# A change to a kernel

A Trainium2 kernel in raw Bass. Each change is traced through the code before it is run; then its result is given, and at the end why.

## The inputs

From the reference program:

~~~python
D_MODEL = 1024
BATCH = 1
SEQ = 256
DEPTH = 1
EPS = 1e-6
NEG_INF = -1e30
FORCE_BONUS = 1e4
NSA_HEADS = 8
NSA_KV_GROUPS = 2
NSA_HPG = NSA_HEADS // NSA_KV_GROUPS
NSA_HEAD_DIM = 64
CMP_BLOCK = 32
CMP_STRIDE = 16
CMP_HIDDEN = 128
SEL_BLOCK = 64
SEL_TOPK = 16
N_LOCAL_FORCED = 2
WINDOW = 512
SEL_Q_CHUNK = 64
Q_BLOCK = 128
MLA_HEADS = 8
MLA_Q_LORA = 256
MLA_KV_LORA = 128
MLA_NOPE_DIM = 64
MLA_ROPE_DIM = 32
MLA_V_DIM = 64
ROPE_THETA = 10000.0
PEER_HEADS = 8
PEER_N_KEYS = 128
PEER_N_EXPERTS = PEER_N_KEYS * PEER_N_KEYS
PEER_QUERY_DIM = 256
PEER_TOPK = 16
PEER_TOKEN_CHUNK = 256
NSA_Q_W = NSA_HEADS * NSA_HEAD_DIM
NSA_KV_W = NSA_KV_GROUPS * NSA_HEAD_DIM
NSA_GATE_W = 3 * NSA_HEADS
MLA_OUT_W = MLA_HEADS * MLA_V_DIM
IN_SPLITS = (NSA_Q_W, NSA_KV_W, NSA_KV_W, NSA_KV_W, NSA_KV_W, NSA_KV_W, NSA_KV_W, NSA_GATE_W,
             MLA_Q_LORA, MLA_KV_LORA, MLA_ROPE_DIM, D_MODEL, D_MODEL)
IN_WIDTH = sum(IN_SPLITS)
~~~

The reference program's inputs, by name, type and shape:

~~~text
x: float32 [1, 256, 1024]
positions: int32 [1, 256]
norm1_g: float32 [1, 1024]
w_in: float32 [1, 1024, 3768]
nsa_cmp_pos_k: float32 [1, 32, 64]
nsa_cmp_w1_k: float32 [1, 2048, 128]
nsa_cmp_w2_k: float32 [1, 128, 64]
nsa_cmp_pos_v: float32 [1, 32, 64]
nsa_cmp_w1_v: float32 [1, 2048, 128]
nsa_cmp_w2_v: float32 [1, 128, 64]
mla_q_norm_g: float32 [1, 256]
mla_kv_norm_g: float32 [1, 128]
mla_w_uq: float32 [1, 256, 768]
mla_w_ukv: float32 [1, 128, 1024]
w_branch_nsa: float32 [1, 512, 1024]
w_branch_mla: float32 [1, 512, 1024]
w_out: float32 [1, 1024, 1024]
norm2_g: float32 [1, 1024]
peer_w_query: float32 [1, 1024, 2048]
peer_sub_keys_1: float32 [1, 128, 128]
peer_sub_keys_2: float32 [1, 128, 128]
peer_expert_down: float32 [1, 16384, 1024]
peer_expert_up: float32 [1, 16384, 1024]
norm_f_g: float32 [1024]
~~~

## The kernel

This version passes the check below. Parts that the changes do not touch are left out, as marked.

~~~python
from contextlib import ExitStack
import numpy as np
import concourse.bass as bass
from concourse import mybir
F32 = mybir.dt.float32
U32 = mybir.dt.uint32
I32 = mybir.dt.int32
ALU = mybir.AluOpType
ACT = mybir.ActivationFunctionType
AXX = mybir.AxisListType.X
P = 128
DM = 1024
TOK = 256
NT = TOK // P
KC = DM // P
HD = 64
NH = 8
NCMP = TOK // 16
ROPE = 32
QKW = HD + ROPE
# ... lines 21 to 24 left out
LOWEST = -3e38
# ... lines 26 to 28 left out
SLOTS = TOP
STEPS = 2 * NH
LAST = STEPS - 1
# ... lines 32 to 41 left out
CHUNKS = [(C_CQ, MLA_W), (C_KCMP, 512), (C_KWIN, 280), (0, 512)] + [(C_GN + 512 * c, 512) for c in range(4)]
CHUNK_UNITS = (2, 7, 10, 14, 16, 18, 20, 22)
class Steps:
    def __init__(self, eng, sem):
        self.eng, self.sem, self.n, self.turn = eng, sem, 0, 0
# ... lines 47 to 55 left out
def bc(ap, dims):
    return bass.AP(ap.tensor, ap.offset, [list(ap.ap[0])] + [list(d) for d in dims])
# ... lines 58 to 66 left out
def block_program(nc, a, out):
    ctx = ExitStack()
    with ctx:
        def sb(name, words, dt=F32):
            return ctx.enter_context(nc.sbuf_tensor(name, [P, words], dt))
        def sem(name):
            return ctx.enter_context(nc.semaphore(name))
        region_q = sb("region_q", 16384)
        region_w = sb("region_w", 16384)
# ... lines 76 to 89 left out
        banks = [ctx.enter_context(nc.psum_tensor(f"bank{i}", [P, 512], F32)) for i in range(4)]
# ... lines 91 to 93 left out
        def view(t, at, *dims):
            n = int(np.prod(dims))
            v = t[:, at:at + n]
            if len(dims) == 2:
                return v.rearrange("p (a b) -> p a b", a=dims[0])
            if len(dims) == 3:
                return v.rearrange("p (a b c) -> p a b c", a=dims[0], b=dims[1])
            return v
        xs = view(x_sb, 0, 2, 1024)
        gt = view(gates, 0, 2, 2048)
        xTv = view(xT, 0, 8, 256)
        gfb = view(xT, 0, 1024)
        oTv = view(oT, 0, 8, 256)
        win = [view(region_q, 4096 * b, 4096) for b in range(2)]
        def chunk(c):
            return win[c % 2][:, 0:8 * CHUNKS[c][1]].rearrange("p (k n) -> p k n", k=KC)
        at = [8192]
        def in_q(*dims):
            v = view(region_q, at[0], *dims)
            at[0] += int(np.prod(dims))
            return v
        biasN = in_q(NH, 384)
# ... lines 116 to 123 left out
        assert at[0] <= 16384
        wq = view(region_q, 0, KC, 2048)
        wbn = view(region_w, 0, 4, 1024)
        wbm = view(region_w, 4096, 4, 1024)
        wo = view(region_w, 8192, KC, 1024)
        at[0] = 4096
        def in_w(*dims):
            v = view(region_w, at[0], *dims)
            at[0] += int(np.prod(dims))
            return v
        w_uqn = in_w(2, NH, HD)
        mlaT = in_w(3, 256)
        rope = in_w(2, 12, 32)
        w_uk = in_w(NH, HD)
        w_uq, w_ukv = view(region_w, 0, 2, NH * QKW), view(region_w, 2 * NH * QKW, NH, 2 * HD)
        w1 = [in_w(16, P) for _ in range(2)]
# ... lines 140 to 153 stand in the diff
        at[0] = 0
        def in_b(*dims):
            v = view(pool_bd, at[0], *dims)
            at[0] += int(np.prod(dims))
            return v
# ... lines 159 to 168 stand in the diff
        biasC = sb("biasC", 256)
        maskC = sb("maskC", 32)
        blkmask = sb("blkmask", 8)
        PTc = sb("PTc", 256)
        coef = sb("coef", 64)
        sums = sb("sums", 56)
        mxs = sb("mxs", 8)
        assert at[0] <= 6400, at[0]
        at[0] = 0
        q_tok = in_b(256)
        q_T = in_b(256)
        top_v = in_b(2, TOP)
        top_if = in_b(2, TOP)
        scrap = in_b(256)
        cand = in_b(256)
        scrap2 = in_b(256)
        hot = in_b(512)
        ts_v = in_b(TOP)
        ab_f = in_b(2, TOP)
        r12 = in_b(2, TOP)
        soft = [in_b(TOP) for _ in range(2)]
        hdn = [in_b(TOP) for _ in range(2)]
        gel = in_b(3, TOP)
        cof = [in_b(TOP) for _ in range(2)]
        diag = in_b(DIAGS, P)
        d_stat = in_b(16)
        assert at[0] <= 5376
        top_i = sb("top_i", 32, U32)
        pos_i = sb("pos_i", 16, U32)
        ab_i = sb("ab_i", 32, U32)
        chosen = [sb(f"chosen{b}", TOP, U32) for b in range(PICKS)]
        pos_i32 = sb("pos_i32", 2, I32)
        x_in = [sem(f"x_in{t}") for t in range(2)]
# ... lines 202 to 213 stand in the diff
        ssq = [sem(f"ssq_x{t}") for t in range(2)]
        xn_ready = sem("xn_ready")
        xt_mm, xt_cp = sem("xt_mm"), sem("xt_cp")
        a_mm, a_cp = sem("a_mm"), sem("a_cp")
        ssq_mla, mla_scaled = sem("ssq_mla"), sem("mla_scaled")
        mt_mm, mt_cp = sem("mt_mm"), sem("mt_cp")
        j_mm = sem("j_mm")
        j_act, j_dve = sem("j_act"), sem("j_dve")
        ang_ready, trig_ready = sem("ang_ready"), sem("trig_ready")
        roped = sem("roped")
        pe_mm, pe_cp = sem("pe_mm"), sem("pe_cp")
        blk_ready = sem("blk_ready")
# ... lines 226 to 229 left out
        s_mm, s_max, p_ready = sem("s_mm"), sem("s_max"), sem("p_ready")
# ... lines 231 to 242 left out
        dn_used, up_used = sem("dn_used"), sem("up_used")
        poly_ready, tanh_ready, cof_ready, diag_ready = (sem(n) for n in ("poly_ready", "tanh_ready", "cof_ready", "diag_ready"))
        xn_in = sem("xn_in")
        hy_ready, ssq3, out_ready, out_sem = sem("hy_ready"), sem("ssq3"), sem("out_ready"), sem("out_sem")
        half_used, hg_ready, out_act = sem("half_used"), sem("hg_ready"), sem("out_act")
        own_dve, own_act, own_pool = sem("own_dve"), sem("own_act"), sem("own_pool")
# ... lines 249 to 256 stand in the diff
            return min(GATE_MM, GATE_PRE + (GATE_MM - GATE_PRE) * (n + 1) // (len(UNITS) + 1))
        def gate_tanh(act, v):
            c, t = v // 2, v % 2
            act.wait_ge(a_mm, 14 + v + 1)
            act.activation(gt[:, t, 512 * c:512 * (c + 1)], banks[6 + v % 2][:, :], ACT.Tanh, scale=0.5).then_inc(a_cp, 1)
        def view_trig_in(v):
# ... lines 263 to 273 left out
        def tile_of(s):
            return s // NH
        def expert_bank(s, half):
            return 2 * tile_of(s) + half
        w_in = a["w_in"]
        tok_rows = [slice(t * P, (t + 1) * P) for t in range(2)]
# ... lines 280 to 288 left out
        cols = [slice(half * 512, (half + 1) * 512) for half in range(2)]
        def up_row(n, at=slice(0, DM)):
            low, slot, _ = up_place(n)
            return ring_dn[slot][:, at] if low else ring_up[:, slot, at]
# ... lines 293 to 295 left out
        block = ctx.enter_context(nc.Block())
        @block.sync
        def _(sp):
            def load_chunk(c):
                c0, n = CHUNKS[c]
                if c == 0:
# ... lines 302 to 309 stand in the diff
                pairs = chunk(c).rearrange("p k (j g c) -> p k j g c", j=4, g=2)
                for g in range(2):
                    for k in range(KC):
                        sp.dma_start(pairs[:, k, :, g, :], w_in[k * P:(k + 1) * P, 256 * g:256 * (g + 1)].rearrange(
                            "p (j c) -> p j c", j=4)).then_inc(win_q_in, 16)
            for t in range(2):
# ... lines 316 to 323 stand in the diff
                sp.dma_start(w2kd[:, c * HD:(c + 1) * HD], a["w2k"]).then_inc(cmp_w_in, 16)
            sp.dma_start(w2v, a["w2v"]).then_inc(cmp_w_in, 16)
            load_chunk(2)
            for v in range(2):
                sp.wait_ge(a_cp, 3 + v)
                for g in range(2):
                    rows = slice(g * HD, (g + 1) * HD)
                    sp.dma_start(kk[v][g][0:HD, :], kvc[v][rows, :]).then_inc(kk_in, 16)
                    sp.dma_start(kk[v][g][HD:P, 0:TOK - 1], kvc[v][rows, 1:TOK]).then_inc(kk_in, 16)
            load_chunk(3)
            for c in range(4, 8):
# ... lines 335 to 346 stand in the diff
            sp.dma_start(wq[:, :, 0:512], query_columns[:, :, 0:512]).then_inc(wq01_in, 16)
            sp.dma_start(wq[:, :, 512:2048], query_columns[:, :, 512:2048]).then_inc(wq_in, 16)
            sp.wait_ge(wo_mm, 4)
            sp.dma_start(gfb, a["norm_f_g"].rearrange("(o n) -> o n", o=1).broadcast_to([P, DM])).then_inc(gf_in, 16)
            sp.wait_ge(out_ready, 1)
            sp.dma_start(out[tok_rows[0], :], xs[:, 0, :]).then_inc(out_sem, 16)
            for half in range(2):
                sp.wait_ge((out_ready, out_act)[half], (2, 1)[half])
                sp.dma_start(out[tok_rows[1], cols[half]], out1(half)).then_inc(out_sem, 16)
            sp.wait_ge(out_sem, 48)
        @block.gpsimd
        def _(pool):
# ... lines 359 to 364 left out
            def rstd(dst, src, n):
                own.link(pool.tensor_scalar(out=dst, in0=src, scalar1=1.0 / n, scalar2=EPS, op0=ALU.mult, op1=ALU.add))
                return pool.tensor_tensor(out=dst, in0=dst, in1=stat[:, 63:64], op=ALU.pow)
# ... lines 368 to 389 left out
            for h in range(NH - 1, -1, -1):
                own.link(pool.tensor_scalar(out=biasN[:, h, :], in0=biasN[:, 0, :], scalar1=-(2.0 ** -(h + 1)), scalar2=None, op0=ALU.mult))
                for t in range(2):
                    span = biasN[:, h, t * P:t * P + (t + 1) * P]
                    pool.affine_select(out=span, in_=span, compare_op=ALU.is_ge, fill=NEG, base=t * P,
                                       pattern=[[-1, (t + 1) * P]], channel_multiplier=1).then_inc(mask_ready, 1)
                if h == 3:
                    for t in range(2):
# ... lines 398 to 403 stand in the diff
                own.link(pool.affine_select(out=span, in_=span, compare_op=ALU.is_ge, fill=0.0, base=t * P - 31,
                                            pattern=[[-16, 16]], channel_multiplier=1))
                own.link(pool.iota(biasC[:, t * P:t * P + 16], [[-16, 16]], base=t * P - 31, channel_multiplier=1,
                                   allow_small_or_imprecise_dtypes=True))
                for h in range(NH - 1, -1, -1):
                    span = biasC[:, t * P + h * 16:t * P + (h + 1) * 16]
# ... lines 410 to 428 left out
            def gather(row, arrived, table, k, s):
                pool.indirect_dma_start(
                    out=row, out_offset=None, in_=table,
                    in_offset=bass.IndirectOffsetOnAxis(ap=chosen[s % PICKS][:, k:k + 1], axis=0)).then_inc(arrived, 16)
# ... lines 433 to 486 left out
        def _(act):
            own = Steps(act, own_act)
            def copy(out_, in_, scale=1.0):
                return act.activation(out_, in_, ACT.Copy, scale=scale)
# ... lines 491 to 496 left out
            for n, name in enumerate(("sub_keys_1", "sub_keys_2")):
                act.dma_start(sk_in[:, n * P:(n + 1) * P], a[name]).then_inc(sk_sem, 16)
            for v, name in enumerate(("pos_k", "pos_v")):
                for half in range(2):
                    act.dma_start(pos_row[half * HD:(half + 1) * HD, v, :],
                                   a[name].rearrange("(l h) d -> h d l", h=2)[half], allow_slow_non_contiguous=True).then_inc(pos_in, 16)
            def a_unit(u, dst, cols=None, scale=1.0):
                act.wait_ge(a_mm, u + 1)
                w = cols or dst.shape[-1]
                return copy(dst, banks[6 + u % 2][:, 0:w], scale)
# ... lines 507 to 509 left out
            for t in range(2):
                act.activation(rope[:, t, 0:8, :], mla_tok[:, t, 0:256].rearrange("p (a b) -> p a b", a=8), ACT.Square,
                               accum_out=stat[:, 4 + 2 * t:5 + 2 * t]).then_inc(ssq_mla, 1)
                act.activation(rope[:, t, 8:12, :], mla_tok[:, t, 256:384].rearrange("p (a b) -> p a b", a=4), ACT.Square,
                               accum_out=stat[:, 5 + 2 * t:6 + 2 * t]).then_inc(ssq_mla, 1)
            a_unit(2, kvc[0]).then_inc(a_cp, 1)
            a_unit(3, kvc[1]).then_inc(a_cp, 1)
            a_unit(4, keyT[0]).then_inc(a_cp, 1)
            for t in range(2):
                a_unit(5 + t, val[0][:, t, :]).then_inc(a_cp, 1)
            a_unit(7, keyT[1]).then_inc(a_cp, 1)
            for t in range(2):
                a_unit(8 + t, val[1][:, t, :], P)
                act.activation(nsag[:, t * 24:(t + 1) * 24], banks[6 + (8 + t) % 2][:, P:P + 24], ACT.Tanh, scale=0.5).then_inc(a_cp, 1)
            act.wait_ge(ang_ready, 1)
            act.activation(trig[:, :, :, :], view_trig_in(ang), ACT.Sin).then_inc(trig_ready, 1)
# ... lines 526 to 544 stand in the diff
            act.wait_ge(kc_mm, 2)
            act.wait_ge(const_ready, 1)
            copy(kcT[0:HD, 0:16], banks[2][0:HD, 0:16])
            copy(kcT[HD:P, 16:32], banks[2][HD:P, 16:32]).then_inc(kc_cp, 1)
            for t in range(2):
                act.wait_ge(sc_max, t + 1)
# ... lines 551 to 553 left out
            for n, (kind, t, j) in enumerate(UNITS):
# ... lines 555 to 557 left out
                K = (t + 1) * P
                for e, h in enumerate(heads(kind, j)):
                    at_sum = (n // 4) * 8 + h
                    act.activation(P_sb[n % 2][:, e, 0:K], S_sb[n % 2][:, e, 0:K], ACT.Exp,
                                   bias=mxs[:, 4 * (n % 2) + 2 + e:4 * (n % 2) + 3 + e],
                                   accum_out=sums[:, at_sum:at_sum + 1]).then_inc(p_ready, 1)
                while KC * (done + 1) <= gate_upto(n - 1):
# ... lines 565 to 569 left out
            for b in range(4):
                act.wait_ge(ot_mm, b + 1)
                t, part = b % 2, b // 2
                copy(oTv[:, 4 * part:4 * part + 4, tok_rows[t]], banks[b][:, :].rearrange("p (a b) -> p a b", a=4)).then_inc(ot_cp, 1)
            def mergedT_copy(t):
                for half in range(2):
                    act.wait_ge(mg_mm, 2 * t + half + 1)
                    copy(xTv[:, 4 * half:4 * half + 4, tok_rows[t]],
# ... lines 578 to 583 left out
            def scaledT_copy(t):
                act.wait_ge(g2_in, 16)
                for half in range(2):
                    act.wait_ge(xt2_mm, 2 * t + half + 1)
                    for k in range(4):
                        last = copy(oTv[:, 4 * half + k, tok_rows[t]], banks[xt2_bank(t, half)][:, k * P:(k + 1) * P],
                                    g2c[:, 4 * half + k:4 * half + k + 1])
                    last.then_inc(xt2_cp, 1)
            def back_copy():
                for half in range(2):
                    act.wait_ge(back_mm, half + 1)
                    own.mark(copy(xn1[:, cols[half]], banks[xt2_bank(1, half)][:, :]))
            def fill_xn1():
                own.wait()
                act.wait_ge(dn_used, NH * SLOTS)
                for half in range(2):
                    copy(xn_ps[:, cols[half]], xn1[:, cols[half]]).then_inc(xn_in, 1)
            def first_query_copy():
                act.wait_ge(q_mm, 1)
                copy(q_T[:, 0:P], first_qT[0]).then_inc(qt_cp, 1)
            def query_copy(p):
                act.wait_ge(q_mm, p + 2)
                copy(q_tok, banks[6][:, 0:256]).then_inc(q_cp, 1)
            def queryT_copy(p):
                act.wait_ge(qt_mm, p)
                copy(q_T, banks[6][:, 256:512]).then_inc(qt_cp, 1)
            def softmax_exp(p):
                act.wait_ge(top_ready, p + 1)
                act.activation(soft[p % 2], ts_v, ACT.Exp, bias=d_stat[:, 0:1], scale=per_token(RSTD, tile_of(p)),
                               accum_out=d_stat[:, 1:2]).then_inc(exp_ready, 1)
            def gelu_tanh(s):
                act.wait_ge(poly_ready, s + 1)
                act.activation(gel[:, 1, :], gel[:, 0, :], ACT.Tanh, scale=per_token(GELU_S1, tile_of(s))).then_inc(tanh_ready, 1)
            def diagonal(k, s):
# ... lines 618 to 621 left out
                act.activation(diag[:, k, :], ident[:, :], ACT.Copy, scale=cof[s % 2][:, k:k + 1]).then_inc(diag_ready, 1)
# ... lines 623 to 633 left out
            for s in range(LAST):
                for k in range(SLOTS):
                    if s == NH - 4 and k == SLOTS - 1:
# ... lines 637 to 643 left out
                if s == NH + 1:
# ... lines 645 to 652 left out
                if s + 1 == NH - 1:
# ... lines 654 to 656 left out
            for nth, k in enumerate(HALVED):
# ... lines 658 to 664 left out
            copy(out1(1), out1(1), stat[:, 27:28]).then_inc(out_act, 1)
        @block.vector
        def _(dve):
            own = Steps(dve, own_dve)
            link = own.link
            for t in range(2):
                dve.wait_ge(x_in[t], 16)
                dve.tensor_tensor_reduce(out=gt[:, t, DM:DM + 512], in0=xs[:, t, 0:512], in1=xs[:, t, 0:512], scale=1.0, scalar=0.0,
# ... lines 673 to 678 left out
            for n in range(4):
                t, half = n // 2, n % 2
                dve.wait_ge(xt_mm, n + 1)
                dve.tensor_tensor(out=xTv[:, 4 * half:4 * half + 4, tok_rows[t]],
                                  in0=banks[xt_bank(t, half)][:, :].rearrange("p (a b) -> p a b", a=4),
                                  in1=bc(g1c[:, 4 * half:4 * half + 1], [[1, 4], [0, P]]), op=ALU.mult).then_inc(xt_cp, 1)
# ... lines 685 to 704 left out
            link(dve.tensor_scalar(out=ang[:, 1, :], in0=ang[:, 1, :], scalar1=magic, scalar2=None, op0=ALU.add))
            link(dve.tensor_scalar(out=ang[:, 1, :], in0=ang[:, 1, :], scalar1=magic, scalar2=None, op0=ALU.subtract))
            for c in (c1, c2, c3):
                link(dve.scalar_tensor_tensor(out=ang[:, 4, :], in0=ang[:, 1, :], scalar=-c, in1=ang[:, 4, :], op0=ALU.mult, op1=ALU.add))
            link(dve.tensor_scalar(out=ang[:, 3, :], in0=ang[:, 4, :], scalar1=float(np.pi / 2), scalar2=None, op0=ALU.add))
            link(dve.tensor_scalar(out=ang[:, 2, :], in0=ang[:, 3, :], scalar1=float(np.pi), scalar2=two_pi, op0=ALU.is_gt, op1=ALU.mult))
# ... lines 711 to 719 stand in the diff
                dve.tensor_tensor(out=mlaT[:, :, tok_rows[t]], in0=banks[2 + t][:, 0:384].rearrange("p (a b) -> p a b", a=3),
                                  in1=bc(gmc[:, 0:1], [[1, 3], [0, P]]), op=ALU.mult).then_inc(mt_cp, 1)
            dve.wait_ge(kk_in, 8 * 16)
            dve.wait_ge(mask_ready, 17)
            for v in range(2):
                for g in range(2):
                    dve.tensor_tensor(out=blk[v][:, :, 16 * g:16 * g + 15],
                                      in0=bc(kk[v][g][:, 0:1], [[2, 16], [16, 15]]),
                                      in1=bc(pos_row[:, v, 0:1], [[1, 16], [0, 15]]), op=ALU.add).then_inc(blk_ready, 1)
            dve.wait_ge(trig_ready, 1)
            dve.wait_ge(j_mm, 3)
            dve.wait_ge(ssq_mla, 4)
            for t in range(2):
                src = bc(mla_tok[:, t, 384:385], [[0, 4], [1, ROPE]])
# ... lines 734 to 736 left out
                dve.tensor_copy(rope[:, t, 8:12, :], src).then_inc(own_dve, 1)
# ... lines 738 to 740 left out
                cos = bc(trig[:, 0, t, 0:1], [[0, 12], [1, 16]])
                sin = bc(trig[:, 1, t, 0:1], [[0, 12], [1, 16]])
# ... lines 743 to 752 left out
                dve.engine_nop().then_inc(roped, 1)
            for t, b in enumerate((3, 0)):
# ... lines 755 to 764 left out
            dve.tensor_copy(hvrep.rearrange("p (g j n) -> p g j n", g=2, j=4),
                            bc(cmpw[:, 4, 32:33], [[16, 2], [0, 4], [1, 16]])).then_inc(hid_ready, 1)
            dve.wait_ge(kc_cp, 1)
            dve.tensor_tensor(out=VBD.rearrange("p (h d) -> p h d", h=NH), in0=bc(banks[2][:, 64:65], [[0, NH], [1, HD]]),
                              in1=bc(blkmask[:, 0:1], [[1, NH], [0, HD]]), op=ALU.mult).then_inc(vbd_ready, 1)
            dve.wait_ge(a_cp, 10)
            link(dve.tensor_scalar(out=nsag[:, :], in0=nsag[:, :], scalar1=0.5, scalar2=0.5, op0=ALU.mult, op1=ALU.add))
            def heads_scaled(dst, src, scal):
                return dve.tensor_tensor(out=dst.rearrange("p (h d) -> p h d", h=NH), in0=src.rearrange("p (h d) -> p h d", h=NH),
                                         in1=bc(scal, [[1, NH], [0, HD]]), op=ALU.mult)
            for t in range(2):
                sc = Sc[:, t * P:(t + 1) * P]
                sc3 = sc.rearrange("p (h n) -> p h n", h=NH)
# ... lines 778 to 780 left out
                dve.tensor_tensor(out=sc3, in0=sc3, in1=bc(coef[:, 32:33], [[1, NH], [0, 16]]), op=ALU.subtract).then_inc(sc_max, 1)
                dve.wait_ge(sc_max, t + 1)
            for t in range(2):
                sc3 = Sc[:, t * P:(t + 1) * P].rearrange("p (h n) -> p h n", h=NH)
                dve.wait_ge(sc_exp, t + 1)
                link(dve.tensor_tensor(out=sc3, in0=sc3, in1=bc(maskC[:, 16 * t:16 * t + 1], [[0, NH], [1, 16]]), op=ALU.mult))
# ... lines 787 to 799 left out
            def combine(gi):
                kind, t, _ = UNITS[4 * gi]
# ... lines 802 to 804 left out
                if kind == "mla":
                    heads_scaled(o_tmp if t == 0 else o_mla1[:, :], banks[4 + gi % 2][:, :], coef[:, 48:49]).then_inc(o_done, 1)
                    return
                which = 1 if kind == "sel" else 2
# ... lines 809 to 812 left out
            N = len(UNITS)
            for n in range(N + 3):
                if 2 <= n < N + 2:
                    m = n - 2
                    w = 2 * (UNITS[m][1] + 1) * P
# ... lines 818 to 821 left out
                if n < N:
                    kind, t, j = UNITS[n]
                    K = (t + 1) * P
                    dve.wait_ge(s_mm, n + 1)
                    if n >= 2:
                        dve.wait_ge(p_ready, 2 * (n - 1))
                    for e, h in enumerate(heads(kind, j)):
                        bias = maskM[:, t * P:t * P + K] if kind == "mla" else biasN[:, h, t * P:t * P + K]
                        m = 4 * (n % 2) + e
                        dve.tensor_tensor_reduce(out=S_sb[n % 2][:, e, 0:K], in0=banks[e][:, 0:K], in1=bias,
                                                 scale=1.0, scalar=LOWEST, op0=ALU.add, op1=ALU.max, accum_out=mxs[:, m:m + 1]).then_inc(own_dve, 1)
# ... lines 833 to 852 left out
            def scaledT_copy(half):
                dve.wait_ge(xt2_mm, half + 1)
                dve.tensor_tensor(out=oTv[:, 4 * half:4 * half + 4, tok_rows[0]],
                                  in0=banks[xt2_bank(0, half)][:, :].rearrange("p (a b) -> p a b", a=4),
                                  in1=bc(g2c[:, 4 * half:4 * half + 1], [[1, 4], [0, P]]), op=ALU.mult).then_inc(xt2_cp, 1)
# ... lines 858 to 866 left out
            def top16(*searches):
                for values, index, src, scratch in searches:
                    own.mark(dve.max(values[:, 0:8], src))
                yield
                own.wait()
                for values, index, src, scratch in searches:
                    own.mark(dve.match_replace(scratch, values[:, 0:8], src, LOWEST))
                for values, index, src, scratch in searches:
                    own.mark(dve.max_index(index[:, 0:8], values[:, 0:8], src))
                yield
                own.wait()
                for values, index, src, scratch in searches:
# ... lines 879 to 881 left out
                for values, index, src, scratch in searches:
# ... lines 883 to 889 left out
            def decode(p, ranks, shift):
# ... lines 891 to 901 left out
                own.mark(dve.tensor_tensor(out=hot4, in0=bc(ab_f[:, 0, ranks.start:ranks.start + 1], [[TOP, 2], [1, 8], [0, n]]),
                                           in1=bc(io16[:, 0:1], [[0, 2], [0, 8], [1, n]]), op=ALU.is_equal))
                yield
                own.wait()
                own.mark(dve.tensor_tensor(out=hot4, in0=hot4, in1=bc(top_if[:, 0, 0:1], [[TOP, 2], [0, 8], [1, n]]), op=ALU.mult))
# ... lines 907 to 914 left out
            def choose_by_eight(p):
                best, rest = slice(0, 8), slice(8, 16)
# ... lines 917 to 926 left out
                own.mark(dve.tensor_tensor(out=few.rearrange("p (a b) -> p a b", a=8), in0=bc(top_v[:, 0, 0:1], [[1, 8], [0, 8]]),
                                           in1=bc(top_v[:, 1, 0:1], [[0, 8], [1, 8]]), op=ALU.add))
# ... lines 929 to 952 left out
                own.mark(dve.tensor_tensor(out=cand.rearrange("p (a b) -> p a b", a=TOP), in0=bc(top_v[:, 0, 0:1], [[1, TOP], [0, TOP]]),
                                           in1=bc(top_v[:, 1, 0:1], [[0, TOP], [1, TOP]]), op=ALU.add))
# ... lines 955 to 969 left out
            def choose(p):
# ... lines 971 to 976 left out
                own.mark(dve.tensor_tensor(out=cand.rearrange("p (a b) -> p a b", a=TOP), in0=bc(top_v[:, 0, 0:1], [[1, TOP], [0, TOP]]),
                                           in1=bc(top_v[:, 1, 0:1], [[0, TOP], [1, TOP]]), op=ALU.add))
# ... lines 979 to 993 left out
                own.mark(dve.tensor_tensor(out=hot4, in0=bc(ab_f[:, 0, 0:1], [[TOP, 2], [1, TOP], [0, TOP]]),
                                           in1=bc(io16[:, 0:1], [[0, 2], [0, TOP], [1, TOP]]), op=ALU.is_equal))
# ... lines 996 to 998 left out
                own.mark(dve.tensor_tensor(out=hot4, in0=hot4, in1=bc(top_if[:, 0, 0:1], [[TOP, 2], [0, TOP], [1, TOP]]), op=ALU.mult))
# ... lines 1000 to 1016 left out
            def dot(k, s):
                dve.wait_ge(dn_in[k % RING], (2 * s + k // RING + 1) * 16)
                row = ring_dn[k % RING]
                dve.tensor_tensor_reduce(out=row, in0=xn_ps[:, :], in1=row, scale=1.0, scalar=0.0,
# ... lines 1021 to 1035 left out
            def add_row(k, at=slice(0, DM)):
                arrived, count = up_landed(LAST * SLOTS + k)
                dve.wait_ge(arrived, count)
                return dve.scalar_tensor_tensor(out=xs[:, 1, at], in0=up_row(LAST * SLOTS + k, at), scalar=cof[1][:, k:k + 1],
                                                in1=xs[:, 1, at], op0=ALU.mult, op1=ALU.add)
            def norm_f(t, at=slice(0, DM)):
                dve.scalar_tensor_tensor(out=xs[:, t, at], in0=xs[:, t, at], scalar=stat[:, 26 + t:27 + t], in1=gfb[:, at],
# ... lines 1043 to 1050 left out
            for s in range(STEPS):
                if tile_of(s) != tile_of(s - 1) or s == 0:
                    dve.wait_ge(xn_in, 2 * tile_of(s) + 2)
                for k in range(SLOTS):
# ... lines 1055 to 1081 left out
                    if s == NH + 1 and k == 8:
                        dve.wait_ge(up_used, NH * SLOTS)
# ... lines 1084 to 1087 left out
                    if s == NH + 4 and k == 8:
# ... lines 1089 to 1111 left out
        def _(pe):
            idn = ident[:, :]
            def mm(out_, lhsT, rhs, start=True, stop=True):
                return pe.matmul(out_, lhsT, rhs, start=start, stop=stop)
# ... lines 1116 to 1118 left out
            def running(n):
                for _ in range(n):
                    mm(banks[0][:, 0:P], idn, idn)
# ... lines 1122 to 1137 left out
            def transposed(w, rows):
                b = a_bank()
                for k in range(KC):
                    last = mm(b[:, 0:TOK], rows(w[:, k, :]), xTv[:, k, :], k == 0, k == KC - 1)
                return last.then_inc(a_mm, 1)
            def by_token(w, t, c0, n):
                b = a_bank()
                for k in range(KC):
# ... lines 1146 to 1152 stand in the diff
                    m = gate_done[0]
                    v, k = m // KC, m % KC
                    c, t = v // 2, v % 2
                    if k == 0:
                        if t == 0:
                            arrived(4 + c)
                        a_bank()
                    last = mm(banks[6 + v % 2][:, :], xTv[:, k, tok_rows[t]], chunk(4 + c)[:, k, :], k == 0, k == KC - 1)
                    if k == KC - 1:
                        last.then_inc(a_mm, 1)
                    gate_done[0] += 1
            for t in range(2):
                b = a_bank()
                for k in range(KC):
                    pe.wait_ge(xt_cp, 2 * t + k // 4 + 1)
                    if t == 0:
# ... lines 1169 to 1176 stand in the diff
            for t in range(2):
                pe.wait_ge(mla_scaled, 2 * t + 2)
                for b in range(3):
                    last = tr(banks[2 + t][:, b * P:(b + 1) * P], mla_tok[:, t, b * P:(b + 1) * P])
                last.then_inc(mt_mm, 1)
            arrived(2)
            transposed(chunk(2), lambda w: w[:, 0:P])
            for t in range(2):
                by_token(chunk(2), t, P, P + 24)
            pe.wait_ge(sk_sem, 32)
            pe.wait_ge(mt_cp, 2)
# ... lines 1188 to 1194 stand in the diff
                    for k in range(2):
                        last = mm(banks[b][:, e * 256:(e + 1) * 256], w_uqn[:, k, 2 * pr:2 * pr + 2, :].rearrange("p h c -> p (h c)"), mlaT[:, k, :], k == 0, k == 1)
                last.then_inc(j_mm, 1)
            for t in range(2):
                for k in range(2):
                    last = mm(banks[4][:, t * 256:(t + 1) * 256], mlaT[:, k, tok_rows[t]], w_uq[:, k, :].rearrange("p (h c) -> p h c", h=NH)[:, :, HD:QKW], k == 0, k == 1)
            last.then_inc(j_mm, 1)
            for n, b in enumerate((5, 2)):
                for e in range(2):
                    pr = 2 * n + e
                    last = mm(banks[b][:, e * 256:(e + 1) * 256], w_uk[:, 2 * pr:2 * pr + 2, :].rearrange("p h c -> p (h c)"), mlaT[:, 2, :])
                last.then_inc(j_mm, 1)
            for t, b in enumerate((3, 0)):
                if t == 1:
                    pe.wait_ge(j_act, 1)
                else:
                    pe.wait_ge(sk_cp, 1)
                mm(banks[b][:, :], mlaT[:, 2, tok_rows[t]], w_ukv[:, :, HD:2 * HD]).then_inc(j_mm, 1)
            pe.wait_ge(win_q_in, 16 * 2 * KC)
            for j in range(4):
                transposed(chunk(3), lambda w, j=j: w[:, j * P:(j + 1) * P])
            for t, b in enumerate((1, 4)):
                pe.wait_ge(roped, 2 if t else 1)
                if t == 0:
                    pe.wait_ge(j_act, 2)
# ... lines 1220 to 1222 left out
            pe.wait_ge(blk_ready, 4)
            pe.wait_ge(cmp_w_in, 80)
            pe.wait_ge(j_act, 3)
            for v in range(2):
                for l in range(16):
                    last = mm(banks[5][:, 32 * v:32 * v + 32], w1[v][:, l, :], blk[v][:, l, :], l == 0, l == 15)
# ... lines 1229 to 1233 left out
            pe.wait_ge(j_act, 4)
            mm(banks[2][:, 0:32], w2kd, cmpw[:, 4, 0:32]).then_inc(kc_mm, 1)
            mm(banks[2][:, 64:128], hvrep, w2v).then_inc(kc_mm, 1)
# ... lines 1237 to 1239 left out
            for t in range(2):
                if t == 1:
                    pe.wait_ge(pe_cp, 1)
                by_group = banks[t][:, 0:P].rearrange("p (g j n) -> p g j n", g=2, j=4)
                for j in range(4):
                    last = mm(by_group[:, :, j, :], qT[:, j, tok_rows[t]], kcT[:, :].rearrange("p (g n) -> p g n", g=2))
# ... lines 1246 to 1253 left out
            pe.wait_ge(pe_cp, 2)
            for t in range(2):
                pe.wait_ge(ptc_cp, t + 1)
                mm(banks[4 + t][:, :], PTc[:, t * P:(t + 1) * P], VBD).then_inc(oc_mm, 1)
            def scores(n):
                kind, t, j = UNITS[n]
                K = (t + 1) * P
                if n == 0:
# ... lines 1262 to 1278 stand in the diff
                pe.wait_ge(p_ready, 2 * n + 2)
                if n >= 2:
                    pe.wait_ge(pt_cp, n - 1)
                elif n == 1:
                    pe.wait_ge(ptc_cp, 2)
                for e in range(2):
                    for c in range(t + 1):
                        at_ = (e * (t + 1) + c) * P
                        last = tr(banks[2 + n % 2][:, at_:at_ + P], P_sb[n % 2][:, e, c * P:(c + 1) * P])
                last.then_inc(pt_mm, 1)
            def values(n):
                kind, t, j = UNITS[n]
# ... lines 1291 to 1297 left out
                for e, h in enumerate(heads(kind, j)):
                    for c in range(t + 1):
                        at_ = (e * (t + 1) + c) * P
                        if kind == "mla":
                            v = vml[:, c, h * HD:(h + 1) * HD]
                        else:
                            v = val[0 if kind == "sel" else 1][:, c, e * HD:(e + 1) * HD]
                        last = mm(banks[4 + gi % 2][:, h * HD:(h + 1) * HD], PT_sb[n % 2][:, at_:at_ + P], v, c == 0, c == t)
                last.then_inc(pv_mm, 1)
            def outputT(b):
                src = (o_nsa[0], o_nsa[1], o_tmp, o_mla1)[b]
                pe.wait_ge(o_done, b + 3)
                for k in range(4):
                    last = tr(banks[b][:, k * P:(k + 1) * P], src[:, k * P:(k + 1) * P])
                last.then_inc(ot_mm, 1)
            N = len(UNITS)
# ... lines 1314 to 1334 left out
            def branch_part(t, n, ks):
                part, half = n // 2, n % 2
                for k in ks:
                    last = mm(banks[y_bank(t, n)][:, :], oTv[:, 4 * part + k, tok_rows[t]],
# ... lines 1339 to 1349 left out
            def w_out_part(t, half, ks):
                pe.wait_ge(mg_cp, 2 * t + max(ks) // 4 + 1)
                for k in ks:
                    last = mm(banks[wo_bank(t, half)][:, :], xTv[:, k, tok_rows[t]], wo[:, k, half * 512:(half + 1) * 512], k == 0, k == KC - 1)
                if KC - 1 in ks:
# ... lines 1355 to 1362 left out
            def back(t, signal):
                pe.wait_ge(xt2_cp, 2 * t + 2)
                for half in range(2):
                    for k in range(4):
                        last = tr(banks[xt2_bank(t, half)][:, k * P:(k + 1) * P], oTv[:, 4 * half + k, tok_rows[t]])
                    last.then_inc(signal, 1)
            def first_query(d, half):
                pe.wait_ge(xt2_cp, half + 1)
                for k in range(4 * half, 4 * half + 4):
                    last = mm(first_qT[d], wq[:, k, d * P:(d + 1) * P], oTv[:, k, tok_rows[0]], k == 0, k == KC - 1)
                if half == 1:
                    last.then_inc(q_mm, 1)
            def query(p):
                t, head = tile_of(p), p % NH
# ... lines 1377 to 1380 left out
                for k in range(KC):
                    last = mm(banks[6][:, 0:256], oTv[:, k, tok_rows[t]], wq[:, k, head * 256:(head + 1) * 256], k == 0, k == KC - 1)
# ... lines 1383 to 1389 left out
            def key_scores(p):
# ... lines 1391 to 1393 left out
                for half in range(2):
                    last = mm(banks[7][:, half * P:(half + 1) * P], q_T[:, half * P:(half + 1) * P], skT[:, half * P:(half + 1) * P])
                last.then_inc(key_mm, 1)
            def weigh(k, s, start=False, stop=(), nth=None):
                pe.wait_ge(diag_ready, s * SLOTS + (k if nth is None else nth) + 1)
                n = s * SLOTS + k
                arrived, count = up_landed(n)
                pe.wait_ge(arrived, count)
                for half in range(2):
                    last = mm(banks[expert_bank(s, half)][:, :], diag[:, k, :], up_row(n, cols[half]), start, half in stop)
                last.then_inc(up_used, 1)
            def weigh_half(k, nth, stop):
                pe.wait_ge(diag_ready, LAST * SLOTS + nth + 1)
                n = LAST * SLOTS + k
                arrived, count = up_landed(n)
                pe.wait_ge(arrived, count)
                return mm(banks[expert_bank(LAST, 0)][:, :], diag[:, k, :], up_row(n, cols[0]), False, stop)
# ... lines 1411 to 1419 left out
            branch_part(0, 3, range(2))
            mergedT(0, 0)
            branch_part(0, 3, range(2, 4))
            pe.wait_ge(wo_in, 16)
            for half in range(2):
# ... lines 1425 to 1430 stand in the diff
            w_out_part(0, 1, range(6, 8))
            pe.wait_ge(wq01_in, 16)
            first_query(0, 0)
            hiddenT(0, 1)
            first_query(1, 0)
            first_query(0, 1)
# ... lines 1437 to 1457 left out
            def weigh_turn(t, k, s):
                pe.wait_ge(diag_ready, s * SLOTS + k + 1)
                pe.wait_ge(up_in[k % RING], (2 * s + k // RING + 1) * 16)
                for half in range(2):
                    last = mm(banks[2 * t + half][:, :], diag[:, k, :], ring_up[:, k % RING, cols[half]], False, False)
                last.then_inc(up_used, 1)
            def query_turn(t, head, p):
                pe.wait_ge(xt2_cp, 2 * t + 2)
                pe.wait_ge(q_cp, p - 1)
                for k in range(KC):
                    last = mm(banks[6][:, 0:256], oTv[:, k, tok_rows[t]], wq[:, k, bass.ds(head * 256, 256)], k == 0, k == KC - 1)
                last.then_inc(q_mm, 1)
            def step_turn(t, s, ask=None, ahead=0):
                for n in range(SLOTS):
# ... lines 1472 to 1474 left out
                    if ask is not None:
                        if k == 5:
                            query_turn(ask, s + 4 - NH * ask, s + 4)
# ... lines 1478 to 1500 left out
            with pe.Fori(4, NH) as i:
                step_turn(0, i, ask=1, ahead=-1)
            weigh(SLOTS - 1, NH - 1, stop=(0, 1))
            weigh(0, NH, start=True)
            with pe.Fori(NH, NH + 4) as i:
                step_turn(1, i, ask=1, ahead=1)
            with pe.Fori(NH + 4, LAST - 1) as i:
# ... lines 1508 to 1510 left out
            for nth, k in enumerate(WEIGHED):
                weigh(k, LAST, stop=(1,) if k == WEIGHED[-1] else (), nth=nth)
            for nth, k in enumerate(HALVED):
                last = weigh_half(k, len(WEIGHED) + nth, stop=k == HALVED[-1])
            last.then_inc(half_used, 1)
_NAMES = {"w_in": "w_in", "norm1_g": "norm1_g", "pos_k": "nsa_cmp_pos_k", "w1k": "nsa_cmp_w1_k", "w2k": "nsa_cmp_w2_k",
          "pos_v": "nsa_cmp_pos_v", "w1v": "nsa_cmp_w1_v", "w2v": "nsa_cmp_w2_v", "mla_q_norm_g": "mla_q_norm_g",
          "mla_kv_norm_g": "mla_kv_norm_g", "w_uq": "mla_w_uq", "w_ukv": "mla_w_ukv", "wb_nsa": "w_branch_nsa",
          "wb_mla": "w_branch_mla", "w_out": "w_out", "norm2_g": "norm2_g", "w_query": "peer_w_query",
          "sub_keys_1": "peer_sub_keys_1", "sub_keys_2": "peer_sub_keys_2", "expert_down": "peer_expert_down",
          "expert_up": "peer_expert_up", "norm_f_g": "norm_f_g", "x": "x", "positions": "positions"}
def kernel(**inputs):
# ... lines 1523 to 1526 left out
    for short, name in _NAMES.items():
# ... lines 1528 to 1531 left out
        args[short] = nc.dram_tensor(f"in_{short}", v.shape, mybir.dt.from_np(v.dtype), kind="ExternalInput").ap()
    out = nc.dram_tensor("out", (TOK, DM), F32, kind="ExternalOutput").ap()
# ... lines 1534 to 1536 left out
~~~

## The check

Each version is built for the chip and then run in the instruction-level simulator with its race detector on. The run must end, and the outputs must be finite and agree with the reference within bounds. A version can fail by a data race, a semaphore race, a deadlock, NaN or inf, wrong values, a read of memory that it has not written, or a refusal by the build. The simulator fills memory that was never written with NaN and refuses most reads of bytes that still belong to an earlier tile.

## Change 1, to the kernel above

~~~diff
--- before.py
+++ after.py
@@ -140,14 +140,17 @@
         kvc = [in_w(256) for _ in range(2)]
         kk = [[in_w(256) for _ in range(2)] for _ in range(2)]
         blk = [in_w(16, 32) for _ in range(2)]
+        assert at[0] <= 14336
+        km = view(region_w, 14336, 8, 256).rearrange("p (j e) n -> p j e n", e=2)
+        at[0] = 2 * NH * QKW + NH * 2 * HD
         mla_tok = in_w(2, MLA_W)
         ropt = [in_w(12, 16) for _ in range(2)]
         trig = in_w(2, 2, 16)
         ang = in_w(5, 32)
         pos_row = in_w(2, 16)
+        assert at[0] <= 4096
         w2kd, w2v, hvrep = sb("w2kd", P)[:, :], sb("w2v", HD)[:, :], sb("hvrep", P)[:, :]
         cmpw = view(sb("cmpw", 320), 0, 5, 64)
-        assert at[0] <= 16384
         ring_dn = [gates[:, 0:1024], gates[:, 1024:2048], dn_spare[:, :], view(pool_bd, 5376, 1024)]
         ring_dn += [view(region_w, 1024 * r, 1024) for r in range(4)]
         ring_up = view(region_w, 4096, RING, 1024)
@@ -159,10 +162,8 @@
         qT = in_b(4, 256)
         keyT = [in_b(256) for _ in range(2)]
         val = [in_b(2, P) for _ in range(2)]
-        qnT = in_b(4, 256)
-        knT = in_b(4, 256)
+        qm = in_b(8, 256).rearrange("p (j e) n -> p j e n", e=2)
         vml = in_b(2, 512)
-        peT = in_b(3, 256)
         VBD = in_b(512)
         nsag = sb("nsag", 48)
         kcT = sb("kcT", 32)
@@ -202,12 +203,14 @@
         win_in = [sem(f"win_in{b}") for b in range(2)]
         win_q_in = sem("win_q_in")
         win0_in = [sem(f"win0_in{k}") for k in range(KC)]
+        win1_in = [sem(f"win1_in{h}") for h in range(2)]
         g1_in = sem("g1_in")
         vec_in, mla_w_in, mla_w_packed, cmp_w_in, g2_in, sk_sem, pos_in = (sem(n) for n in (
             "vec_in", "mla_w_in", "mla_w_packed", "cmp_w_in", "g2_in", "sk_sem", "pos_in"))
         wbn_in, wbm_in, wo_in, wq_in, gf_in = (sem(n) for n in ("wbn_in", "wbm_in", "wo_in", "wq_in", "gf_in"))
         wq01_in = sem("wq01_in")
         kk_in = sem("kk_in")
+        clear = sem("clear")
         id_ready, mask_ready, const_ready = sem("id_ready"), sem("mask_ready"), sem("const_ready")
         sk_mm, sk_cp = sem("sk_mm"), sem("sk_cp")
         rstd1, rstd_mla, rstd2, rstd3 = (sem(n) for n in ("rstd1", "rstd_mla", "rstd2", "rstd3"))
@@ -249,8 +252,7 @@
         UNITS = [(kind, t, j) for kind in ("sel", "win", "mla") for t in range(2) for j in range(4)]
         def heads(kind, j):
             return (2 * j, 2 * j + 1) if kind == "mla" else (j, 4 + j)
-        def rope_quad(h):
-            return 2 * (h % 2) + h // 2 % 2
+        HALVES = (slice(0, HD), slice(HD, P))
         GATE_MM = 4 * NT * KC
         GATE_HID, GATE_CMP, GATE_PRE = 11, 18, 20
         def gate_upto(n):
@@ -302,8 +304,12 @@
                     for k in range(KC):
                         sp.dma_start(chunk(0)[:, k, :], w_in[k * P:(k + 1) * P, c0:c0 + n]).then_inc(win0_in[k], 16)
                     return
-                if c >= 2:
-                    sp.wait_ge(a_mm, CHUNK_UNITS[c - 2])
+                if c == 1:
+                    for half in range(2):
+                        sp.dma_start(chunk(1)[:, :, 256 * half:256 * (half + 1)],
+                                     w_in[:, c0 + 256 * half:c0 + 256 * (half + 1)].rearrange("(k p) n -> p k n", p=P)).then_inc(win1_in[half], 16)
+                    return
+                sp.wait_ge(a_mm, CHUNK_UNITS[c - 2])
                 if c != 3:
                     sp.dma_start(chunk(c), w_in[:, c0:c0 + n].rearrange("(k p) n -> p k n", p=P)).then_inc(win_in[c % 2], 16)
                     return
@@ -316,8 +322,10 @@
                 sp.dma_start(xs[:, t, :], a["x"][tok_rows[t], :]).then_inc(x_in[t], 16)
             load_chunk(0)
             load_chunk(1)
+            sp.wait_ge(win0_in[KC - 1], 16)
             sp.dma_start(w_uq, a["w_uq"].rearrange("(k p) n -> p k n", p=P)).then_inc(mla_w_in, 16)
             sp.dma_start(w_ukv, a["w_ukv"].rearrange("p (h c) -> p h c", h=NH)).then_inc(mla_w_in, 16)
+            sp.wait_ge(win1_in[1], 16)
             for v, name in enumerate(("w1k", "w1v")):
                 sp.dma_start(w1[v], a[name].rearrange("(l p) n -> p l n", p=P)).then_inc(cmp_w_in, 16)
             for c in range(2):
@@ -335,12 +343,18 @@
                 load_chunk(c)
                 if c == 5:
                     sp.wait_ge(j_mm, 7)
+                    sp.wait_ge(blk_ready, 4)
+                    sp.wait_ge(roped, 2)
+                    sp.wait_ge(ssq_mla, 4)
                     sp.dma_start(wbn, a["wb_nsa"].rearrange("(k p) n -> p k n", p=P)).then_inc(wbn_in, 16)
             sp.wait_ge(pe_cp, 2)
             sp.wait_ge(vbd_ready, 1)
             sp.wait_ge(kc_cp, 1)
             sp.dma_start(wbm, a["wb_mla"].rearrange("(k p) n -> p k n", p=P)).then_inc(wbm_in, 16)
-            sp.dma_start(wo, a["w_out"].rearrange("(k p) n -> p k n", p=P)).then_inc(wo_in, 16)
+            out_rows = a["w_out"].rearrange("(k p) n -> p k n", p=P)
+            sp.dma_start(wo[:, 0:6, :], out_rows[:, 0:6, :]).then_inc(wo_in, 16)
+            sp.wait_ge(s_mm, len(UNITS))
+            sp.dma_start(wo[:, 6:8, :], out_rows[:, 6:8, :]).then_inc(wo_in, 16)
             sp.wait_ge(ot_cp, 4)
             sp.wait_ge(a_mm, CHUNK_UNITS[-1])
             query_columns = a["w_query"].rearrange("(k p) n -> p k n", p=P)
@@ -398,6 +412,8 @@
                         for part, width in enumerate((256, 128)):
                             pool.wait_ge(ssq_mla, 2 * t + part + 1)
                             rstd(stat[:, 8 + 2 * t + part:9 + 2 * t + part], stat[:, 4 + 2 * t + part:5 + 2 * t + part], width).then_inc(rstd_mla, 1)
+            pool.memset(qm, 0.0)
+            pool.memset(km, 0.0).then_inc(clear, 1)
             own.link(pool.memset(maskC[:, :], 1.0))
             for t in range(2):
                 span = maskC[:, t * 16:(t + 1) * 16]
@@ -526,19 +542,28 @@
             act.wait_ge(sk_mm, 1)
             copy(skT[:, :], banks[3][:, 0:256]).then_inc(sk_cp, 1)
             mla_scale = float(np.float32(QKW ** -0.5))
+            def by_rows(dst, b, n, scale=1.0):
+                pairs = banks[b][:, :].rearrange("p (a b) -> p a b", a=2)
+                for e, rows in enumerate(HALVES):
+                    last = copy(dst[rows, 2 * n:2 * n + 2, e, :], pairs[rows], scale)
+                last.then_inc(j_act, 1)
+            act.wait_ge(clear, 1)
             for b in range(2):
                 act.wait_ge(j_mm, b + 1)
-                copy(qnT[:, 2 * b:2 * b + 2, :], banks[b][:, :].rearrange("p (a b) -> p a b", a=2), mla_scale).then_inc(j_act, 1)
+                by_rows(qm, b, b, mla_scale)
             for n, b in enumerate((5, 2)):
                 act.wait_ge(j_mm, 4 + n)
-                copy(knT[:, 2 * n:2 * n + 2, :], banks[b][:, :].rearrange("p (a b) -> p a b", a=2)).then_inc(j_act, 1)
+                by_rows(km, b, n)
             for j in range(4):
                 a_unit(10 + j, qT[:, j, :], scale=HD ** -0.5).then_inc(a_cp, 1)
             for t, b in enumerate((1, 4)):
                 act.wait_ge(pe_mm, t + 1)
                 src = banks[b][:, 0:384].rearrange("p (a b) -> p a b", a=3)
-                copy(peT[:, 0:2, tok_rows[t]], src[:, 0:2, :], mla_scale)
-                copy(peT[:, 2, tok_rows[t]], src[:, 2, :]).then_inc(pe_cp, 1)
+                for quad in range(4):
+                    rows, e = slice(32 * quad, 32 * (quad + 1)), 1 - quad // 2
+                    copy(qm[rows, quad % 2::2, e, tok_rows[t]], src[rows, 0:2, :], mla_scale)
+                    last = copy(km[rows, quad % 2::2, e, tok_rows[t]], bc(src[rows, 2, 0:1], [[0, 2], [1, P]]))
+                last.then_inc(pe_cp, 1)
             act.wait_ge(hid_u, 1)
             act.activation(cmpw[:, 2, :], cmpw[:, 1, :], ACT.Tanh, scale=GELU_S).then_inc(hid_t, 1)
             gate_tanh(act, 0)
@@ -711,9 +736,12 @@
             link(dve.tensor_tensor(out=ang[:, 3, :], in0=ang[:, 3, :], in1=ang[:, 2, :], op=ALU.subtract))
             dve.tensor_scalar(out=ang[:, 3:5, :], in0=ang[:, 3:5, :], scalar1=3.1415925, scalar2=-3.1415925, op0=ALU.min, op1=ALU.max).then_inc(ang_ready, 1)
             dve.wait_ge(mla_w_in, 32)
-            for k in range(2):
-                dve.tensor_copy(w_uqn[:, k, :, :], w_uq[:, k, :].rearrange("p (h c) -> p h c", h=NH)[:, :, 0:HD]).then_inc(mla_w_packed, 1)
-            dve.tensor_copy(w_uk, w_ukv[:, :, 0:HD]).then_inc(mla_w_packed, 1)
+            for e in range(2):
+                for k in range(2):
+                    dve.tensor_copy(w_uqn[:, k, :, :].rearrange("p (j e) c -> p j e c", e=2)[:, :, 1 - e, :],
+                                    w_uq[:, k, :].rearrange("p (j e c) -> p j e c", e=2, c=QKW)[:, :, e, 0:HD]).then_inc(mla_w_packed, 1)
+                dve.tensor_copy(w_uk.rearrange("p (j e) c -> p j e c", e=2)[:, :, 1 - e, :],
+                                w_ukv.rearrange("p (j e) c -> p j e c", e=2)[:, :, e, 0:HD]).then_inc(mla_w_packed, 1)
             dve.wait_ge(vec_in, 32)
             for t in range(2):
                 dve.wait_ge(mt_mm, t + 1)
@@ -1146,7 +1174,7 @@
                     last = mm(b[:, 0:n], xTv[:, k, tok_rows[t]], w[:, k, c0:c0 + n], k == 0, k == KC - 1)
                 return last.then_inc(a_mm, 1)
             def arrived(c):
-                pe.wait_ge(win_in[c % 2], 16 * (c // 2 + (1 if c in (1, 3) else 0)))
+                pe.wait_ge(win_in[c % 2], 16 * (c // 2 - c % 2))
             gate_done = [0]
             def gate_step(upto):
                 while gate_done[0] < upto:
@@ -1169,8 +1197,9 @@
                         pe.wait_ge(win0_in[k], 16)
                     last = mm(b[:, 0:MLA_W], xTv[:, k, tok_rows[t]], chunk(0)[:, k, :], k == 0, k == KC - 1)
                 last.then_inc(a_mm, 1)
-            arrived(1)
             for b in range(3):
+                if b % 2 == 0:
+                    pe.wait_ge(win1_in[b // 2], 16)
                 transposed(chunk(1), lambda w, b=b: w[:, b * P:(b + 1) * P])
             for t in range(2):
                 by_token(chunk(1), t, 384, P)
@@ -1188,7 +1217,7 @@
             for n in range(2):
                 last = tr(banks[3][:, n * P:(n + 1) * P], sk_in[:, n * P:(n + 1) * P])
             last.then_inc(sk_mm, 1)
-            pe.wait_ge(mla_w_packed, 3)
+            pe.wait_ge(mla_w_packed, 6)
             for b in range(2):
                 for e in range(2):
                     pr = 2 * b + e
@@ -1262,17 +1291,12 @@
                     pe.wait_ge(sc_max, 2)
                 else:
                     pe.wait_ge(s_max, n)
-                rope_part = kind == "mla"
-                for e in range(2):
-                    rows = slice(e * HD, (e + 1) * HD)
-                    q_part, k_part = (qnT, knT[:, j, :]) if rope_part else (qT, keyT[0 if kind == "sel" else 1])
-                    last = mm(banks[e][:, 0:K], q_part[rows, j, tok_rows[t]], k_part[rows, 0:K], True, not rope_part)
-                if rope_part:
-                    for e, h in enumerate(heads(kind, j)):
-                        at_ = 32 * rope_quad(h)
-                        quad = slice(at_, at_ + 32)
-                        last = pe.matmul(banks[e][:, 0:K], peT[quad, h // 4, tok_rows[t]], peT[quad, 2, 0:K], start=False, stop=True,
-                                         tile_position=(at_, 0))
+                for e, rows in enumerate(HALVES):
+                    if kind == "mla":
+                        q_part, k_part = qm[:, j, 1 - e, tok_rows[t]], km[:, j, 1 - e, 0:K]
+                    else:
+                        q_part, k_part = qT[rows, j, tok_rows[t]], keyT[0 if kind == "sel" else 1][rows, 0:K]
+                    last = mm(banks[e][:, 0:K], q_part, k_part)
                 last.then_inc(s_mm, 1)
             def turn(n):
                 t = UNITS[n][1]
@@ -1425,6 +1449,7 @@
                 w_out_part(0, half, range(4))
                 if half == 0:
                     mergedT(0, 1)
+            pe.wait_ge(wo_in, 32)
             w_out_part(0, 0, range(4, 8))
             w_out_part(0, 1, range(4, 6))
             hiddenT(0, 0)
~~~

### Trace

1. The hunks in order.
 - region_w: `km` at 14336, and `mla_tok`, `ropt`, `trig`, `ang`, `pos_row` moved to 2560 on.
 - pool_bd: `qm` replaces `qnT`, `knT`, `peT`.
 - New semaphores `win1_in[2]` and `clear`.
 - `rope_quad` goes, `HALVES` comes.
 - SP: chunk 1 in two DMAs; two throttling waits; three more waits before `wbn`; `wo` in two DMAs, both on `wo_in`.
 - Pool: memsets of `qm` and `km`.
 - ACT: `by_rows`, and quad copies into `qm`/`km`.
 - DVE: head-swapped packing, six increments.
 - PE: `arrived` formula, `win1_in` waits, `mla_w_packed` 6, single-matmul MLA scores, `wo_in` 32.

2. Space in region_w, in words. From 4096: `w_uqn` 1024 to 5120, `mlaT` 768 to 5888, `rope` 768 to 6656, `w_uk` 512 to 7168, `w1` 4096 to 11264, `kvc` 512 to 11776, `kk` 1024 to 12800, `blk` 1024 to 13824. That is below 14336, and `km` fills 14336 to 16384 exactly. The low part starts at 1536 + 1024 = 2560. With MLA_W = 256 + 128 + 32 = 416, `mla_tok` ends at 3392, `ropt` at 3776, `trig` at 3840, `ang` at 4000, `pos_row` at 4032. Both asserts hold, and pool_bd shrinks by 768 words.

3. Does `wbn` (words 0 to 4096) now overwrite live data? `j_mm` 7 counts 2+1+2+2 and covers `w_uq`/`w_ukv` reads. `blk_ready` 4 covers `pos_row`. `ssq_mla` 4 covers ACT's squares of `mla_tok`. The PE transposes of `mla_tok` precede `j_mm`. `roped` 2 follows the DVE reads of `trig`, `ropt` and the rope columns, and the Sin read of `ang` precedes `trig_ready`, which DVE waits for first. Each moved tensor has a wait. None of those signals needs chunks 6 or 7, so SP does not lock itself.

4. Chunk counts. Chunk 0 uses `win0_in`, chunk 1 `win1_in`, chunk 3 `win_q_in`. `16 * (c // 2 - c % 2)` gives c=2: 16, c=4: 32, c=6: 48, c=5: 16, c=7: 32. The increments are chunks 2, 4, 6 on `win_in[0]` and 5, 7 on `win_in[1]`, so the counts match. Blocks b=0,1 need columns 0 to 256 and follow `win1_in[0]`; b=2 and the 384 columns follow `win1_in[1]`. Each half has its own semaphore.

5. Are the zeros written before ACT's parts? Pool's `km` memset increments `clear`; each Q7 core does its share of `qm` before its share of `km`, and completion needs all eight cores. ACT waits `clear` 1 before `by_rows`. Pool reaches the memsets after `ssq_mla`, signalled earlier on ACT, so no cycle forms. No printed line uses words 14336 on before then.

6. Head mapping. Packing puts head 2j+e into slot 1-e, so the projection's rows 0 to 63 hold head 2j+1 and rows 64 to 127 hold head 2j. `by_rows` puts rows 0 to 63 in slot 0 and 64 to 127 in slot 1. Scores for e read slot 1-e: e=0 reads slot 1, head 2j, correct. For rope, head h sat in quad 2(h%2) + (h//2)%2, block h//4. For h=5, j=2: quad 2, block 1. The new copy for quad 2 uses e=0, j in {0,2}, and block 1 lands at j=2. For h=6, j=3: quad 1, slot 1, j in {1,3}, block 1 gives 3. Both land right. The other 32 rows are zero in both operands. Scaling by `mla_scale` covers both q parts, not k. The key source repeats through a zero step, a read only, with 32 partitions starting at 0, 32, 64, 96.

7. Counts after that. `by_rows` increments `j_act` once per call, four in all, as the waits 1 to 4 expect. `mla_w_packed` gets 3 per e, six. `pe_cp` still gets one per t after all eight copies, and PE waits `pe_cp` 2 before the unit scores. Each score bank still has one group per e, start and stop in one matmul.

8. `wo`. The first DMA covers words 8192 to 14336, after `kc_cp` and the rest as before. The second covers `km` after `sp.wait_ge(s_mm, len(UNITS))`, 24, the last read of `km`. No byte is overwritten early.

9. The counts of `wo_in`. SP issues `wo[:, 0:6, :]` with +16, waits only for `s_mm` 24, then issues `wo[:, 6:8, :]` with +16 on the same semaphore. PE later has `pe.wait_ge(wo_in, 16)` and reads `wo[:, 0:4]`, then `wo_in` 32 and reads 4 to 7. Does anything make the first DMA complete before the second starts incrementing? `s_mm` comes from PE, whose score units use `qT`, `keyT`, `qm`, `km` and never `wo`. SP has no wait on `wo_in`.

10. PE reaches `wo_in` 16 after the score units, so SP may already have issued the second DMA. Both can be in flight, and the value 16 can be built from either or a mixture. The Trainium skill's DMA page says completion is not FIFO per issuing engine, and that two DMAs in flight on one semaphore let a wait pass before the earlier one has fully landed. Being on one SP queue is therefore no closure. In wall time the first DMA is issued much earlier, but no semaphore expresses that.

11. Do other printed waits meet such an intermediate value? `cmp_w_in` 80, `kk_in` 128, `mla_w_in` 32, `win_q_in` 256 and `out_sem` 48 wait for the full total. `win0_in`, `win1_in`, `x_in`, and `wq01_in` against `wq_in`, separate each arrival awaited apart. Chunks on one `win_in` are separated by `a_mm` waits that imply the earlier chunk was consumed. `wo_in` 16 is the new unseparated case. The 32 wait is complete and sound.

12. Weighing. The remapping, zeroing, space and releases all follow. The intermediate wait on `wo_in` is met by increments of two unordered DMAs, whatever the actual timing. Numbers would likely be right in a run, so the detector's complaint about the semaphore is forecast first; data exposure of `wo[:, 0:4]` is its consequence. The remaining doubt is whether the detector takes two DMAs of one queue as ordered.

Verdict before the run: it fails with a semaphore race (chance of passing: 22 in 100).

### Result

The version failed with a semaphore race.

~~~text
SemaphoreRace: PE (I-6039) waits for semaphore $125 wo_in >= 16, which can be met by SP (I-119) (incremented it to 16) and also by SP (I-121) (incremented it to 32): on hardware the wait may pass after either.
~~~

## Trying a fix

Steps 9 and 10 found this fault. I-119 and I-121 are the `wo[:, 0:6, :]` and `wo[:, 6:8, :]` DMAs, and I-6039 is PE's `pe.wait_ge(wo_in, 16)`. The second start must be ordered after the first full 16; a wait on SP supplies that.

~~~diff
--- before.py
+++ after.py
@@ -355,4 +355,5 @@
             sp.dma_start(wo[:, 0:6, :], out_rows[:, 0:6, :]).then_inc(wo_in, 16)
             sp.wait_ge(s_mm, len(UNITS))
+            sp.wait_ge(wo_in, 16)
             sp.dma_start(wo[:, 6:8, :], out_rows[:, 6:8, :]).then_inc(wo_in, 16)
             sp.wait_ge(ot_cp, 4)
~~~

With `sp.wait_ge(wo_in, 16)` in front of the second DMA, its increments come after all those that PE's first wait counts, so 16 means that the first part landed and 32 that both did. The awaited DMA is already issued and needs nothing later from SP, so no cycle forms. Totals and space stay unchanged. The remaining risk is a second fault in the moved `region_w` tensors or in left-out lines, which the first message could hide. Chance of passing: 88 in 100.

The patched version passed the check.

The run confirms that the added wait removes the reported race and that no other fault stops the check; the patched version was not run on a chip. The patch cures the fault and keeps the split. It gives up the overlap of the two `wo` DMAs, and SP's later loads also stand behind the wait. The cause's "must be ordered after the first full 16" is too strong: a semaphore for each part would also do.

## Why change 1 failed

The rule that decides the case is in the Trainium skill's DMA page: completion is not FIFO per issuing engine, and two DMAs in flight on one semaphore can fill each other's count. The kernel before the change had one DMA on `wo_in`, so 16 meant all of it.

On a chip the matmuls of `w_out_part(0, half, range(4))` could read `wo` before it had landed. The skill page supports that harm, though the first DMA's early issue makes it unlikely; not run.

The trace in hindsight. The forecast was right, and steps 9 and 10 decided it. Recounting gives 4032 and 13824 words in region_w, 768 words saved in pool_bd, `arrived` values 16, 32, 48 and 16, 32, `j_mm` 7, six packing increments, and 80 for `cmp_w_in`. The doubt in step 12, whether two DMAs of one queue count as ordered, is settled for the increments of these two on `wo_in`: the checker does not take them so. Step 3 rests partly on left-out lines for the reads before `roped`, and step 5 on unprinted ones for early use of `km`'s words. The patched version keeps both parts unchanged and passed.

To carry over. When a consumer waits for an earlier DMA alone and a later one increments the same semaphore, as after a split, give each its own semaphore, or check that the later one is issued only after a wait showing that the earlier has landed; the consumer's own wait, signalled on to the issuer, shows that too.
